# A change to a kernel

A Trainium2 kernel in raw Bass. Each change is traced through the code before it is run; then its result is given, and at the end why.

## The inputs

From the reference program:

~~~python
D_MODEL = 1024
BATCH = 1
SEQ = 2048
DEPTH = 1
DEC_BATCH = 8
DEC_SEQ = 1
PAST_LEN = 16384
PAGE_SIZE = 128
D_MIX = D_MODEL
W_A = D_MIX // 2
W_B = D_MIX - W_A
CHUNK = 128
H_A = 4
P_A = W_A // H_A
GROUP_B = 16
G_B = W_B // GROUP_B
N_STATE = 64
D_IN = 2 * W_A + W_B
N_EXPERTS = 16
N_EXPERT_GROUPS = 4
EXPERTS_PER_GROUP = N_EXPERTS // N_EXPERT_GROUPS
TOP_K = 2
D_FF_EXPERT = D_MODEL // 4
DEEPNORM_ALPHA = (2 * DEPTH) ** 0.25
DEEPNORM_BETA = (8 * DEPTH) ** -0.25
LN_EPS = 1e-5
DT_MIN = 1e-3
DT_MAX = 1e-1
kernel_name = "hymba_gmlp_s5_sharedrouter_moe_step"
~~~

The reference program's inputs, by name, type and shape:

~~~text
x_prompt: float32 [1, 2048, 1024]
x_sample: float32 [8, 1, 1024]
state_ssm_re: float32 [1, 8, 32, 64]
state_ssm_im: float32 [1, 8, 32, 64]
w_in: float32 [1, 1024, 1536]
w_out: float32 [1, 1024, 1024]
ln_v_g: float32 [1, 512]
ln_v_b: float32 [1, 512]
w_s: float32 [1, 4, 128, 128]
b_s: float32 [1, 4, 128]
ssm_a_re: float32 [1, 32, 64]
ssm_a_im: float32 [1, 32, 64]
ssm_log_dt: float32 [1, 32]
ssm_b_re: float32 [1, 32, 64, 16]
ssm_b_im: float32 [1, 32, 64, 16]
ssm_c_re: float32 [1, 32, 16, 64]
ssm_c_im: float32 [1, 32, 16, 64]
ssm_d: float32 [1, 32, 16]
w_glu: float32 [1, 32, 16, 16]
b_glu: float32 [1, 32, 16]
ln1_g: float32 [1, 1024]
ln1_b: float32 [1, 1024]
ln2_g: float32 [1, 1024]
ln2_b: float32 [1, 1024]
w_router: float32 [1024, 16]
router_bias: float32 [16]
w_gate: float32 [1, 16, 1024, 256]
w_up: float32 [1, 16, 1024, 256]
w_down: float32 [1, 16, 256, 1024]
~~~

## The kernel

This version passes the check below. Parts that the changes do not touch are left out, as marked.

~~~python
from contextlib import ExitStack, contextmanager
import concourse.bass as bass
from concourse import mybir
P = 128
F32 = mybir.dt.float32
# ... lines 6 to 11 stand in the diff
AX = mybir.AxisListType.X
D = 1024
KD = D // P
SEQ = 2048
NS = 8
WA = 512
FT = WA // P
HA = 4
G, Q, N = 32, 16, 64
PAIRS = G // 2
L = 16
HALF = L // 2
K = SEQ // L
SUP = 512
NSUP = SEQ // SUP
KS = SUP // L
CH = SEQ // P
E = 16
# ... lines 30 to 36 left out
class Place:
    END = 229344
    def __init__(self, nc, at):
        self.nc, self.at = nc, at
    def __call__(self, name, shape, dt=F32):
        size = 4
        for n in shape[1:]:
            size *= n
        assert self.at + size <= self.END, f"{name} ends at {self.at + size}"
        tensor = self.nc.alloc_sbuf_tensor_at(name, shape, dt, offset=self.at)
        self.at += -(-size // 32) * 32
        return tensor
class Chain:
    def __init__(self, engine, sem):
        self.engine, self.sem, self.n, self.base = engine, sem, 0, None
# ... lines 52 to 57 left out
    def mark(self, instruction):
        instruction.then_inc(self.sem, 1)
        self.n += 1
    def settle(self):
        self.engine.wait_ge(self.sem, self.value())
    def enter(self, i, per):
        self.before, self.per = self.n, per
        self.base, self.n = i * per + self.before, 0
    def leave(self, times):
        assert self.n == self.per, f"{self.n} steps an iteration, not {self.per}"
        self.base, self.n = None, self.before + times * self.per
def cmul(mul, add, sub, out_re, out_im, ar, ai, br, bi, t):
    return [(mul, t[0], ar, br), (mul, t[1], ai, bi), (mul, t[2], ar, bi), (mul, t[3], ai, br)], [
        (sub, out_re, t[0], t[1]), (add, out_im, t[2], t[3])]
def hybrid_step(nc, a, o):
    ctx = ExitStack()
    with ctx, nc.allow_non_contiguous_dma(reason="small parameters are laid out by state"):
        KB = 1024
        keep = Place(nc, 17408)
        def sb(name, shape, dt=F32, where=keep):
            return where(name, shape, dt)
# ... lines 79 to 82 left out
        def sems(names):
            return [phase_sem(n) for n in names.split()]
# ... lines 85 to 106 left out
        xts = sb("xts", [P, KD, NS])
# ... lines 108 to 110 left out
        base = keep.at
        pa = Place(nc, base)
        w_xs = sb("w_xs", [P, KD, WA], where=pa)
        xt = sb("xt", [P, KD, SEQ], where=pa)
# ... lines 115 to 124 left out
        craw = s_mat[:, 0, :].rearrange("p (m t n) -> p m t n", m=2, t=2)
        xsin = q_mat[0:NS].rearrange("p a b d q -> p (a b d q)")
# ... lines 127 to 133 left out
        with phase() as ph:
# ... lines 135 to 139 left out
            (id_zero, id_ready, w_v_in, xs_in, prm_in, b_in, c_in, d_in,
             xt_act, xt_dve, xs_prod, u_prod, xs_out, u_out, c_turned, c_copied, st_prod,
             st_out, kv_prod, kv_out, v_ready, q_ready, par3, sin1, lam_ready, cq_ready, ust_ready,
             dch, ach, gch, xsT_prod, xsT_out, k_stored, d_masked, kz, us_prod, us_out) = sems("""id_zero id_ready w_v_in
# ... lines 144 to 156 left out
            def _(sp):
                for c in range(4):
                    sp.dma_start(xin[:, c, :], x_rows[c * P:(c + 1) * P, :]).then_inc(load_x[c], 16)
                for f in range(FT):
                    for w, at in ((w_xs, 2 * WA), (w_u, 0)):
                        sp.dma_start(w[:, :, f * P:(f + 1) * P], w_in[:, :, at + f * P:at + (f + 1) * P]).then_inc(w_in_f[f], 16)
                def stores(s):
                    for f in range(FT):
                        sp.wait_ge(xs_out, s * FT + f + 1)
                        sp.dma_start(u_dram[f * P:(f + 1) * P, :, bass.ds(s * KS, KS)], ust[:, f]).then_inc(ust_stored[f], 16)
                        sp.wait_ge(st_out, s * 4 + f + 1)
                        sp.dma_start(sq_dram[s * 4 + f, :, 0, :], s_mat[:, f % 2, :]).then_inc(s_stored[f % 2], 16)
                with sp.Fori(0, NSUP - 1) as s:
                    for c in range(4):
                        sp.wait_ge(turned[c], s + 1)
                        sp.dma_start(xin[:, c, :], x_rows[bass.ds((s * 4 + 4 + c) * P, P), :]).then_inc(load_x[c], 16)
# ... lines 173 to 179 left out
                sp.dma_start(k_dram[2 * P:, :], tv[0:(HALF - 1) * Q].rearrange("p a b -> p (a b)")[:, 0:WA]).then_inc(k_stored, 16)
# ... lines 181 to 188 left out
            def _(gp):
# ... lines 190 to 193 left out
                gp.dma_start(braw[:, 0], bass.AP(tensor=a["ssm_b_re"].tensor, offset=0,
                             ap=[[Q, P], [2 * N * Q, PAIRS], [1, Q]])).then_inc(b_in, 16)
                gp.dma_start(braw[:, 1], bass.AP(tensor=a["ssm_b_im"].tensor, offset=0,
                             ap=[[Q, P], [2 * N * Q, PAIRS], [1, Q]])).then_inc(b_in, 16)
                gp.dma_start(d_row[:], bass.AP(tensor=a["ssm_d"].tensor, offset=0,
# ... lines 199 to 207 left out
                def q_pair(pair, b):
                    sh = [P, L, Q]
                    lr = lag_re[:, pair, :].unsqueeze(2).broadcast_to(sh)
                    li = lag_im[:, pair, :].unsqueeze(2).broadcast_to(sh)
                    cr = c_re[:, pair, :].unsqueeze(1).broadcast_to(sh)
                    cn = c_ni[:, pair, :].unsqueeze(1).broadcast_to(sh)
                    t = [tq[:, k, :].rearrange("p (d q) -> p d q", q=Q) for k in range(4)]
                    for k, (x, y) in enumerate([(cr, lr), (cn, li), (cn, lr), (cr, li)]):
                        ch.mark(gp.tensor_tensor(t[k], x, y, ALU.mult))
                    ch.settle()
                    gp.tensor_tensor(q_mat[:, b, 0], t[0], t[1], ALU.add).then_inc(q_ready, 1)
                    gp.tensor_tensor(q_mat[:, b, 1], t[2], t[3], ALU.subtract).then_inc(q_ready, 1)
# ... lines 220 to 224 left out
                with gp.Fori(0, PAIRS // 2 - 1) as i:
# ... lines 226 to 231 left out
                    ch.leave(PAIRS // 2 - 1)
            @block.scalar
            def _(act):
                act.dma_start(prm[:, 0, :], bass.AP(tensor=a["ssm_a_re"].tensor, offset=0,
                              ap=[[1, P], [P, PAIRS]])).then_inc(prm_in, 16)
                act.dma_start(prm[:, 1, :], bass.AP(tensor=a["ssm_a_im"].tensor, offset=0,
                              ap=[[1, P], [P, PAIRS]])).then_inc(prm_in, 16)
# ... lines 239 to 251 stand in the diff
                                   tp[0][:, :].rearrange("p (k n) -> p k n", k=4)).then_inc(xt_act, 1)
                def u_tile(s, f):
                    act.wait_ge(u_prod, s * FT + f + 1)
                    nc.scalar.activation(ya[:, f, bass.ds(s * SUP, SUP)], pu[f % 2][:, :],
# ... lines 256 to 261 stand in the diff
                act.wait_ge(c_turned, 1)
                pc = pst[:, :].rearrange("p (m c) -> p m c", m=2)
                nc.scalar.copy(c_re[:].rearrange("p a b -> p (a b)"), pc[:, 0, :]).then_inc(c_copied, 1)
                nc.scalar.mul(c_ni[:].rearrange("p a b -> p (a b)"), pc[:, 1, :], -1.0).then_inc(c_copied, 1)
                act.wait_ge(xsT_prod, 1)
                nc.scalar.copy(xts[:], tp[0][:, 0:KD * NS].rearrange("p (k n) -> p k n", n=NS)).then_inc(xsT_out, 1)
# ... lines 268 to 274 left out
                with act.Fori(1, NSUP - 1) as s:
# ... lines 276 to 279 left out
                nc.scalar.activation(us[:, 0, :], pu[0][0:NS, :], ACT.Gelu_apprx_tanh).then_inc(us_out, 1)
                for f in range(FT):
                    if f == FT - 1:
                        act.wait_ge(xs_prod, NSUP * FT)
                        act.dma_start(w_xs[:], w_in[:, :, WA:2 * WA]).then_inc(w_v_in, 16)
                    u_tile(NSUP - 1, f)
            @block.vector
            def _(dve):
# ... lines 288 to 290 left out
                def turned_x(s, c):
                    dve.wait_ge(turned[c], s + 1)
                    v.tensor_copy(xt[:, 4:8, bass.ds(s * SUP + c * P, P)],
# ... lines 294 to 335 left out
                have = 1
                while have < L:
                    sh = [P, have, PAIRS]
                    br, bi = (x[:, have, :].unsqueeze(1).broadcast_to(sh) for x in (p_re, p_im))
                    ar, ai = p_re[:, 1:have + 1, :], p_im[:, 1:have + 1, :]
# ... lines 341 to 365 left out
                sh = [P, PAIRS, Q]
# ... lines 367 to 381 left out
                def v_pair(pair, b):
                    sh = [P, L, Q]
                    lr, li = (x[:, pair, :].unsqueeze(2).broadcast_to(sh) for x in (lv_re, lv_im))
                    br, bi = (x[:, pair, :].unsqueeze(1).broadcast_to(sh) for x in (bb_re, bb_im))
# ... lines 386 to 389 left out
                    v.tensor_tensor(v_re[:, b], t[0], t[1], ALU.subtract).then_inc(v_ready, 1)
# ... lines 391 to 401 left out
                def results(s, f, first):
# ... lines 403 to 408 left out
                    v.tensor_copy(k_lag[:, :, bass.ds((s * 4 + f) * 2 * Q, 2 * Q)], pkv[:, :, :]).then_inc(kv_out, 1)
# ... lines 410 to 446 left out
            def _(pe):
# ... lines 448 to 471 left out
                def pair_mats(s, f, first):
# ... lines 473 to 485 left out
                    for h in range(2):
                        for m, (vm, cm) in enumerate(((v_re, cb_re), (v_im, cb_im))):
# ... lines 488 to 495 left out
                pe.wait_ge(c_in, 128)
                for m in range(2):
                    for h in range(2):
                        mm = t.transpose(pst[:, (2 * m + h) * P:(2 * m + h + 1) * P], craw[:, m, h, :], ident[:])
                mm.then_inc(c_turned, 1)
                pe.wait_ge(xs_in, 16)
                for k in range(KD):
                    mm = t.transpose(tp[0][:, k * NS:(k + 1) * NS], xsin[:, k * P:(k + 1) * P], ident[0:NS, 0:NS])
# ... lines 504 to 516 left out
                with pe.Fori(1, NSUP - 1) as s:
# ... lines 518 to 521 left out
                for w, banks, out in ((w_xs, pxs, xs_out), (w_u, pu, u_out)):
                    pe.wait_ge(out, (NSUP - 1) * FT)
                    for k in range(KD):
                        mm = t.matmul(banks[0][0:NS, :], xts[:, k, :], w[:, k, :], start=(k == 0), stop=(k == KD - 1))
# ... lines 526 to 530 left out
        pc = Place(nc, base + 80 * KB)
        cos_k, sin_k = sb("cos_k", [P, PAIRS, K], where=pc), sb("sin_k", [P, PAIRS, K], where=pc)
        us1 = sb("us1", [P, G, NS], where=Place(nc, Place.END - G * NS * 4))
        toep = sb("toep", [P, L, WA], where=pc)
        with phase() as ph:
            pt = Place(nc, base + 128 * KB)
            wst = sb("wst", [P, HA, P], where=pt)
# ... lines 538 to 541 left out
            vg = sb("vg", [P, 4, WA], where=pt)
            vn = sb("vn", [P, 4, WA], where=pt)
            wsr = vg[:, 3, :].rearrange("p (h m) -> p h m", h=HA)
            gt = k_lag
            st = sb("st", [P, 4, 6], where=pt)
            spare = sb("spare_b", [P, 1], where=pt)
            ag = sb("ag", [P, 4, 2], where=pt)
            rs = sb("rs", [P, 4, 2], where=pt)
# ... lines 550 to 556 stand in the diff
            assert pt.at <= Place.END - G * NS * 4
            pv = [ph.enter_context(nc.psum_tensor(f"pv{i}", [P, WA], F32)) for i in range(2)]
            pg = [ph.enter_context(nc.psum_tensor(f"pg{i}", [P, HA, P], F32)) for i in range(2)]
            pw = ph.enter_context(nc.psum_tensor("pw", [P, HA, P], F32))
            pr = ph.enter_context(nc.psum_tensor("pr", [P, HA, P], F32))
            psv = ph.enter_context(nc.psum_tensor("psv", [NS, WA], F32))
# ... lines 563 to 571 stand in the diff
            def _(sp):
                sp.dma_start(wsr, a["w_s"][0].rearrange("h l m -> l h m")).then_inc(ws_in, 16)
                sp.dma_start(bs_row[:], bass.AP(tensor=a["b_s"].tensor, offset=0,
                             ap=[[0, P], [P, HA], [1, P]])).then_inc(row_in, 16)
                sp.dma_start(gs_row, bass.AP(tensor=a["ln_v_g"].tensor, offset=0, ap=[[0, NS], [1, WA]])).then_inc(smp_in, 16)
# ... lines 577 to 582 stand in the diff
                sp.wait_ge(vs_set, 1)
                sp.dma_start(o["v_sample"][0, :, 0, :], vs[:]).then_inc(vs_stored, 16)
                sp.wait_ge(vs_stored, 16)
# ... lines 586 to 629 stand in the diff
                    ch.mark(v.tensor_tensor(tw[:, 1], xi, xi, ALU.mult))
                    ch.mark(v.tensor_tensor(tw[:, 2], xr, xi, ALU.mult))
                    ch.settle()
                    ch.mark(v.tensor_tensor(yr, tw[:, 0], tw[:, 1], ALU.subtract))
                    ch.mark(v.tensor_scalar(yi, tw[:, 2], 2.0, None, ALU.mult))
                    ch.settle()
                    unit_length(yr, yi)
                def unit_length(yr, yi):
                    ch.mark(v.tensor_tensor(tw[:, 0], yr, yr, ALU.mult))
                    ch.mark(v.tensor_tensor(tw[:, 1], yi, yi, ALU.mult))
                    ch.settle()
                    ch(v.tensor_tensor(tw[:, 0], tw[:, 0], tw[:, 1], ALU.add))
                    ch(v.tensor_scalar(tw[:, 0], tw[:, 0], -0.5, 1.5, ALU.mult, ALU.add))
                    ch.mark(v.tensor_tensor(yr, yr, tw[:, 0], ALU.mult))
                    ch.mark(v.tensor_tensor(yi, yi, tw[:, 0], ALU.mult))
                    ch.settle()
                for _ in range(4):
                    dst = (w16[:, cur, 0, :], w16[:, cur, 1, :])
                    square(*src, *dst)
                    src, cur = dst, 1 - cur
# ... lines 650 to 667 stand in the diff
                        square(*src, *dst)
                        src, cur = dst, 1 - cur
                v.memset(tw[:, 3], 0.0).then_inc(tables_set, 1)
                dve.wait_ge(rowsum, 1)
                dve.wait_ge(row_in, 16)
                dve.wait_ge(col_in, 32)
                for h in range(HA):
# ... lines 675 to 677 left out
                def normalise(src, n, b, var, rstd, ready, out):
                    ch.mark(v.bn_stats(st[0:n, b, :], src))
                    ch.settle()
                    v.memset(spare[:], 0.0)
                    ch(v.bn_aggr(ag[0:n, b, :], st[0:n, b, :]))
                    v.tensor_scalar(rs[0:n, b, 0:1], ag[0:n, b, 1:2], EPS, None, ALU.add).then_inc(var, 1)
                    dve.wait_ge(rstd, ready)
                    return v.tensor_scalar(out, src, ag[0:n, b, 0:1], rs[0:n, b, 1:2], ALU.subtract, ALU.mult)
                def norm_tile(c, b, first=False):
                    dve.wait_ge(v_gelu, c + 1)
                    if not first:
                        dve.wait_ge(gate_prod, c - 3)
                    normalise(vg[:, b, :], P, b, var_set, rstd_set, c + 1, vn[:, b, :]).then_inc(v_norm, 1)
                def gate_tile(c, b):
                    dve.wait_ge(gate_prod, c + 1)
                    for h in range(HA):
                        ch.mark(v.scalar_tensor_tensor(gt[:, b % 2, h * P:(h + 1) * P], pg[b % 2][:, h, :], g_col[:, h:h + 1],
                                                       gate_b[:, h, :], ALU.mult, ALU.add))
                    ch.settle()
                    part = ya[:, :, bass.ds(c * P, P)]
# ... lines 698 to 709 stand in the diff
                ch(v.tensor_tensor(vs[:], vs[:], gs_row, ALU.mult))
                v.tensor_tensor(vs[:], vs[:], bs8[:], ALU.add).then_inc(vs_set, 1)
                dve.wait_ge(vs_set, 1)
                for h in range(HA):
                    ch.mark(v.tensor_scalar(mixs[:, 0, h * P:(h + 1) * P], vs[:, h * P:(h + 1) * P],
                                            w00[:, 0, h:h + 1], w00[:, 1, h:h + 1], ALU.mult, ALU.add))
                ch.settle()
                v.tensor_tensor(mixs[:, 0, :], mixs[:, 0, :], us[:, 0, :], ALU.mult).then_inc(mixa_set, 1)
                for c in range(CH - 4, CH):
                    gate_tile(c, c % 4)
                dve.wait_ge(w_turned, 2)
                v.tensor_copy(mixs_t[:, 0:FT, :], pmt[:, :].rearrange("p (f s) -> p f s", s=NS)).then_inc(mixa_set, 1)
            @block.tensor
            def _(pe):
                t = nc.tensor
                def gate(c):
                    pe.wait_ge(v_norm, c + 1)
                    if c >= 2:
                        pe.wait_ge(gated, c - 1)
                    for h in range(HA):
                        mm = t.matmul(pg[c % 2][:, h, :], vn[:, c % 4, h * P:(h + 1) * P], wst[:, h, :], start=True, stop=True)
                    mm.then_inc(gate_prod, 1)
                for c in range(CH + LAG):
                    if c == 2:
                        pe.wait_ge(ws_in, 16)
# ... lines 735 to 749 stand in the diff
                        pe.wait_ge(ones_set, 2)
                        t.matmul(pr[:, :, :].rearrange("p h l -> p (h l)"), ones[:], wst[:].rearrange("p h l -> p (h l)"),
                                 start=True, stop=True).then_inc(rowsum, 1)
                    if c >= LAG:
                        gate(c - LAG)
                pe.wait_ge(mixa_set, 1)
                for f in range(FT):
                    mm = t.transpose(pmt[:, f * NS:(f + 1) * NS], mixs[:, 0, f * P:(f + 1) * P], ident[0:NS, 0:NS])
                mm.then_inc(w_turned, 1)
        yb = sb("yb", [P, FT, SEQ], where=Place(nc, base))
        w_out = sb("w_out", [P, KD, D], where=Place(nc, base + 32 * KB))
        w_out_in = nc.alloc_semaphore("w_out_in")
        with phase() as ph:
            PS = 4
            ps_ = Place(nc, base + 32 * KB)
            umat = sb("umat", [P, PS, 2, 2, K + NS], where=ps_)
# ... lines 766 to 768 left out
            ps_.at = base + 64 * KB
            hst = sb("hst", [P, 2, 2, K + 1], where=ps_)
            pt = Place(nc, base + 128 * KB)
            ytok = sb("ytok", [P, L, 8, Q], where=pt)
            pt.at = base + 144 * KB
            h_rows = sb("h_rows", [NS, 2, G * N], where=Place(nc, base + 128 * KB))
            rot = sb("rot", [P, 8, K], where=pt)
# ... lines 776 to 779 left out
            ys_row = sb("ys_row", [NS, WA], where=ps_)
            assert ps_.at <= base + 80 * KB
# ... lines 782 to 792 left out
            (wg_in, wg_set, col_in, s_prod, y_prod, w_rot, h_set, bus_set, y_gelu, y_turned, yb_set,
             glu_prod, glu_sig, glu_set, cdch, h0_in, h0_turned, h0_set, hs_set, ys_prod, ys_set, ys_gelu, ys_turned,
             ys_copied, gs_prod, gs_sig, mix_set, st_turned, st_copied, out_stored, fin_set, fin_turned,
             fin_copied, v_zero) = sems("""wg_in wg_set c_col_in s_prod y_prod w_rot h_set bus_set
# ... lines 797 to 804 left out
            def _(sp):
                def u_view(pair, h, g):
                    return u_dram[bass.ds((pair * 2 + g) * Q, Q), h * HALF:(h + 1) * HALF, :].rearrange("q j k -> j q k")
                def load(pair, b):
                    for h in range(2):
                        for g in range(2):
                            sp.dma_start(umat[:, b, h, g, 0:K], u_view(pair, h, g)).then_inc(pair_in[b], 16)
                    sp.dma_start(umat[:, b, 1, :, K:K + NS], us1[:, bass.ds(pair * 2, 2), :]).then_inc(pair_in[b], 16)
# ... lines 813 to 832 left out
            def _(gp):
                gp.dma_start(wglu[:], bass.AP(tensor=a["w_glu"].tensor, offset=0,
                             ap=[[Q, P], [P * Q, FT], [1, Q]])).then_inc(wg_in, 16)
                gp.dma_start(bglu[:], bass.AP(tensor=a["b_glu"].tensor, offset=0, ap=[[1, P], [P, FT]])).then_inc(col_in, 16)
                gp.dma_start(d8, bass.AP(tensor=a["ssm_d"].tensor, offset=0, ap=[[0, NS], [1, WA]])).then_inc(col_in, 16)
                gp.wait_ge(wg_in, 16)
                gp.tensor_copy(wbd, wglu[:].unsqueeze(2).broadcast_to([P, FT, 8, Q])).then_inc(wg_set, 1)
# ... lines 840 to 846 left out
            def _(act):
                def quad(i):
                    for b in range(4):
                        act.wait_ge(y_prod, i * 4 + b + 1)
                        for g in range(2):
                            nc.scalar.activation(ytok[:, :, 2 * b + g, :], py[b % 2][g][:, 0],
                                                 ACT.Gelu_apprx_tanh).then_inc(y_gelu, 1)
# ... lines 854 to 859 left out
                act.wait_ge(col_in, 32)
# ... lines 861 to 866 left out
                nc.scalar.activation(mixs[:, 1, :], ys_row[:, 0:WA], ACT.Gelu_apprx_tanh).then_inc(ys_gelu, 1)
                act.wait_ge(ys_turned, 1)
                nc.scalar.copy(yts[:, 0], pst[1][:, 0, 0:FT * NS].rearrange("p (f s) -> p f s", s=NS)).then_inc(ys_copied, 1)
# ... lines 870 to 874 left out
            def _(dve):
# ... lines 876 to 880 left out
                def scan_pair(pair, b, first):
# ... lines 882 to 887 left out
                    v.tensor_copy(bus[:, :, pair, :], pst[b][:, :, K:K + NS]).then_inc(bus_set, 1)
                    ch.settle()
                    ch.mark(v.tensor_tensor(t[4], t[0], t[1], ALU.add))
                    v.tensor_tensor(t[5], t[2], t[3], ALU.subtract).then_inc(w_rot, 1)
# ... lines 892 to 904 left out
                    v.tensor_tensor(hst[:, b, 1, 1:K + 1], t[2], t[3], ALU.add).then_inc(h_set, 1)
# ... lines 906 to 928 left out
                sh = [P, PAIRS, NS]
# ... lines 930 to 938 left out
                dve.wait_ge(col_in, 32)
# ... lines 940 to 949 left out
            def _(pe):
                t = nc.tensor
                def states(pair, slot, first, count):
# ... lines 953 to 957 left out
                    for r in range(2):
                        for g in range(2):
                            lhs = [smat[:, slot, h, r, g * N:(g + 1) * N] for h in range(2)]
# ... lines 961 to 1040 left out
        TILES = CH + 1
# ... lines 1042 to 1044 left out
        with phase() as ph:
# ... lines 1046 to 1051 left out
            mixt = [sb(f"mixt_{n}", [P, 2, KD, P], F32R, where=pt) for n in ("high", "low")]
# ... lines 1053 to 1059 left out
            rs = sb("rs1", [P, 2, 2], where=pt)
# ... lines 1061 to 1065 left out
            (row_in, half_set, wo_low, wo_low_dve, wo_high, wo_masked, mix_masked, mix_high, mix_low, o_prod, z_set, var_set, rstd_set, x1_set, ax1_set, x1_turned, x1t_act,
             x1t_dve, r_prod, r_set, sc_zero, ddch) = sems("""row1_in half_set wo_low wo_low_dve wo_high wo_masked mix_masked mix_high mix_low o_prod z_set var1_set
# ... lines 1068 to 1077 left out
            def _(sp):
                for b in range(2):
                    sp.dma_start(z[:, b, :], a["x_prompt"][0, b * P:(b + 1) * P, :]).then_inc(z_in[b], 16)
                for dst, name in ((g1_row, "ln1_g"), (b1_row, "ln1_b")):
                    sp.dma_start(dst[:], bass.AP(tensor=a[name].tensor, offset=0, ap=[[0, P], [1, D]])).then_inc(row_in, 16)
                sp.dma_start(w_r[:], a["w_router"].rearrange("(k p) e -> p k e", p=P)).then_inc(row_in, 16)
# ... lines 1084 to 1089 left out
                with sp.Fori(0, CH // 2 - 1) as i:
                    for b in range(2):
                        sp.wait_ge(x1_set, i * 2 + b + 1)
                        sp.dma_start(z[:, b, :], a["x_prompt"][0, bass.ds((i * 2 + 2 + b) * P, P), :]).then_inc(z_in[b], 16)
                        stores(i * 2 + b, b)
                sp.wait_ge(x1_set, CH - 1)
                sp.dma_start(z[0:NS, 0, :], a["x_sample"][:, 0, :]).then_inc(z_in[0], 16)
# ... lines 1097 to 1099 left out
                sp.dma_start(x1_dram[SEQ:, :], x1[0:NS, 0, :]).then_inc(x1_stored[0], 16)
                sp.wait_ge(ax1_set, CH + 1)
                sp.dma_start(acc_dram[SEQ:SEQ + NS, :], ax1[0:NS, 0, :]).then_inc(ax1_stored[0], 16)
                sp.dma_start(acc_dram[SEQ + NS:, :], ax1[:, 1, :]).then_inc(ax1_stored[1], 16)
# ... lines 1104 to 1108 left out
            def _(gp):
# ... lines 1110 to 1112 left out
                def low(c, b, n=P):
                    gp.wait_ge(mix_masked, c * 2 + 2)
                    for h, src in enumerate(mixer(c)):
                        part = slice(h * FT, (h + 1) * FT)
                        gp.tensor_tensor(mixt[1][:, b, part, 0:n], src, mix_bits[:, b, part, 0:n].bitcast(F32),
                                         ALU.subtract).then_inc(mix_low, 1)
                def root(c, b, n=P):
                    gp.wait_ge(var_set, c + 1)
                    gp.tensor_tensor(rs[0:n, b, 1:2], rs[0:n, b, 0:1], neg_half[0:n], ALU.pow).then_inc(rstd_set, 1)
                low(0, 0)
                for k in range(1, KD, 2):
                    gp.wait_ge(wo_masked, k + 1)
                    gp.tensor_tensor(wo[1][:, k, :], w_out[:, k, :], wo_bits[:, k, :].bitcast(F32), ALU.subtract).then_inc(wo_low, 1)
# ... lines 1126 to 1135 left out
            def _(act):
                def high(c, b, n=P):
                    act.wait_ge(mix_low, c * 2 + 2)
                    nc.scalar.copy(mixt[0][:, b, :, 0:n], mix_bits[:, b, :, 0:n].bitcast(F32)).then_inc(mix_high, 1)
                def tile(c, b, half, n=P):
# ... lines 1141 to 1147 left out
                    nc.scalar.copy(x1t[:, b, 0:4, 0:n], ptr[0][:, :, 0:n]).then_inc(x1t_act, 1)
# ... lines 1149 to 1153 left out
                for k in range(KD):
                    act.wait_ge((wo_low_dve, wo_low)[k % 2], k // 2 + 1)
                    nc.scalar.copy(wo[0][:, k, :], wo_bits[:, k, :].bitcast(F32)).then_inc(wo_high, 1)
# ... lines 1157 to 1175 left out
            def _(dve):
                v = nc.vector
                ch = Chain(dve, ddch)
                def mask(c, b, first, n=P):
                    if not first:
                        dve.wait_ge(o_prod, c - 1)
                    for h, src in enumerate(mixer(c)):
                        v.tensor_scalar(mix_bits[:, b, h * FT:(h + 1) * FT, 0:n], src.bitcast(I32), HIGH, None,
                                        ALU.bitwise_and).then_inc(mix_masked, 1)
                def norm(c, b, first, half, n=P):
                    dve.wait_ge(z_in[b], (half + 1) * 16)
                    dve.wait_ge(o_prod, c + 1)
                    for m in range(2):
                        cols = slice(m * SUP, (m + 1) * SUP)
                        v.scalar_tensor_tensor(z[0:n, b, cols], z[0:n, b, cols], ALPHA, po[b][m][0:n, :], ALU.mult,
# ... lines 1191 to 1194 left out
                    ch.settle()
                    v.memset(spare[:], 0.0)
                    ch(v.bn_aggr(ag[0:n, b, :], st[0:n, b]))
                    v.tensor_scalar(rs[0:n, b, 0:1], ag[0:n, b, 1:2], EPS, None, ALU.add).then_inc(var_set, 1)
# ... lines 1199 to 1202 left out
                    ch(v.scalar_tensor_tensor(z[0:n, b, :], z[0:n, b, :], ag[0:n, b, 0:1], g1_row[0:n, :], ALU.subtract, ALU.mult))
                    dve.wait_ge(rstd_set, c + 1)
                    v.scalar_tensor_tensor(x1[0:n, b, :], z[0:n, b, :], rs[0:n, b, 1:2], b1_row[0:n, :], ALU.mult,
# ... lines 1206 to 1211 left out
                mask(0, 0, True)
                dve.wait_ge(w_out_in, 16)
                for k in range(KD):
                    v.tensor_scalar(wo_bits[:, k, :], w_out[:, k, :].bitcast(I32), HIGH, None,
                                    ALU.bitwise_and).then_inc(wo_masked, 1)
                    if k % 2 == 0:
                        dve.wait_ge(wo_masked, k + 1)
                        v.tensor_tensor(wo[1][:, k, :], w_out[:, k, :], wo_bits[:, k, :].bitcast(F32), ALU.subtract).then_inc(wo_low_dve, 1)
                mask(1, 1, True)
                dve.wait_ge(row_in, 48)
                for b in range(2):
                    mask(2 + b, b, False)
# ... lines 1224 to 1226 left out
                for b in range(2):
                    mask(4 + b, b, False)
                    norm(2 + b, b, False, 1)
                    turn(1 + b, 1 - b, b == 0)
                with dve.Fori(2, CH // 2 - 1) as i:
                    ch.enter(i - 2, 8)
                    for b in range(2):
                        mask(i * 2 + 2 + b, b, False)
                        norm(i * 2 + b, b, False, i)
                        turn(i * 2 + b - 1, (b + 1) % 2)
                    ch.leave(CH // 2 - 3)
                mask(CH, 0, False, NS)
# ... lines 1239 to 1245 left out
            def _(pe):
                t = nc.tensor
                def out(c, b, first, start=False, n=P):
                    pe.wait_ge(mix_high, c + 1)
                    if not first:
                        pe.wait_ge(z_set, c * 2 - 2)
                    for m in range(2):
# ... lines 1253 to 1259 stand in the diff
                def turn(c, b, first, n=P):
                    pe.wait_ge(x1_set, c + 1)
                    if not first:
                        pe.wait_ge(x1t_act, c)
                        pe.wait_ge(x1t_dve, c)
                    for k in range(KD):
# ... lines 1266 to 1275 left out
                pe.wait_ge(row_in, 48)
# ... lines 1277 to 1285 left out
                with pe.Fori(2, CH // 2) as i:
# ... lines 1287 to 1296 left out
        ROWS = SEQ + NS
        NT = (2 * ROWS + E * (P - 1)) // P
# ... lines 1299 to 1301 left out
        with phase() as ph:
            pt = Place(nc, base)
            def tmp(name, shape, dt=F32):
                return sb(name, shape, dt, where=pt)
            bi, m1, oh1, oh2, msk, tot, pos, bas = (tmp(n, [P, TILES, E]) for n in
                                                    ("bi", "m1", "oh1", "oh2", "msk", "tot", "pos", "bas"))
# ... lines 1308 to 1312 left out
            posi, posj = tmp("posi", [P, TILES], I32), tmp("posj", [P, TILES], I32)
# ... lines 1314 to 1343 left out
            (nothing_set, consts, rb_in, oh_set, cnt_prod, tables_set, hot_set, list_prod, lists_set, w_dma, weights_ready,
             edch, gi_set, si_set, x_turned, xt_act, xt_dve, gu_prod, silu_set, h_set, h_turned, ht_set, d_prod, yo_act,
             yo_dve, added, te_set) = sems("""nothing_set consts rb_in oh_set cnt_prod tables_set2 hot_set list_prod
# ... lines 1347 to 1369 left out
            def _(gp):
                io = dict(allow_small_or_imprecise_dtypes=True)
                gp.dma_start(rb[:], bass.AP(tensor=a["router_bias"].tensor, offset=0, ap=[[0, P], [1, E]])).then_inc(rb_in, 16)
# ... lines 1373 to 1391 left out
                def gather(i, b, first):
# ... lines 1393 to 1395 left out
                    gp.tensor_copy(gi[:, b:b + 1], g_idx[:, bass.ds(i, 1)]).then_inc(gi_set, 1)
# ... lines 1397 to 1400 left out
                def add(i, b, first):
                    if not first:
                        gp.wait_ge(added, i * 16)
                    gp.tensor_copy(si[:, b:b + 1], s_idx[:, bass.ds(i, 1)]).then_inc(si_set, 1)
# ... lines 1405 to 1424 left out
            def _(dve):
# ... lines 1426 to 1438 left out
                def first_max(x, weight, out, n):
                    sh = [P, TILES, n]
# ... lines 1441 to 1503 left out
                for k in range(2):
                    sh, st_ = [P, TILES, P], [P, TILES, NT]
# ... lines 1506 to 1511 left out
                    tt(hot, hot, id1[:].unsqueeze(2).broadcast_to(st_), ALU.mult).then_inc(hot_set, 1)
# ... lines 1513 to 1557 left out
            def _(act):
                def turn(i):
                    act.wait_ge(x_turned, i + 1)
                def turn_b(i, b):
                    act.wait_ge(x_turned, i + 1)
                    nc.scalar.copy(xgt[:, b, 0:4, :], pt_x[0][:, :, :]).then_inc(xt_act, 1)
# ... lines 1564 to 1572 left out
                def result(i, b, first):
# ... lines 1574 to 1576 left out
                    nc.scalar.copy(yo[:, b, 0:SUP], pd[0][:, :]).then_inc(yo_act, 1)
# ... lines 1578 to 1660 left out
        with phase() as ph:
            pt = Place(nc, base)
            SL = 4
# ... lines 1664 to 1668 left out
            rs = sb("rs2", [P, SL, 2], where=pt)
            nh, spare = sb("nh", [P, 1], where=pt), sb("spare_g", [P, 1], where=pt)
            (row_in, nh_set, var_set, rstd_set, centred, scaled, out_set, gdch) = sems("""row2_in nh_set var2_set rstd2_set centred
# ... lines 1672 to 1676 left out
            def _(sp):
                for dst, name in ((g2_row, "ln2_g"), (b2_row, "ln2_b")):
                    sp.dma_start(dst[:], bass.AP(tensor=a[name].tensor, offset=0, ap=[[0, P], [1, D]])).then_inc(row_in, 16)
                for b in range(SL):
                    sp.dma_start(zi[:, b, :], acc_dram[b * P:(b + 1) * P, :]).then_inc(acc_in[b], 16)
                with sp.Fori(0, CH // SL - 1) as i:
                    for b in range(SL):
                        sp.wait_ge(scaled, i * SL + b + 1)
                        sp.dma_start(zi[:, b, :], acc_dram[bass.ds((i * SL + SL + b) * P, P), :]).then_inc(acc_in[b], 16)
                sp.wait_ge(scaled, CH - SL + 1)
                sp.dma_start(zi[0:NS, 0, :], acc_dram[SEQ:SEQ + NS, :]).then_inc(acc_in[0], 16)
            @block.scalar
            def _(act):
                def scale(c, b, turn, n=P):
                    act.wait_ge(centred, c + 1)
                    act.wait_ge(rstd_set, c + 1)
                    if not (isinstance(turn, int) and turn == 0):
                        act.wait_ge(y_stored[b], turn * 16)
                    nc.scalar.mul(zo[0:n, b, :], zi[0:n, b, :], rs[0:n, b, 1:2]).then_inc(scaled, 1)
                def store(c, b):
                    act.wait_ge(out_set, c + 1)
                    act.dma_start(o["y_prompt"][0, bass.ds(c * P, P), :], zo[:, b, :]).then_inc(y_stored[b], 16)
# ... lines 1699 to 1715 left out
            def _(gp):
                gp.memset(nh[:], -0.5).then_inc(nh_set, 1)
                gp.wait_ge(nh_set, 1)
                gp.wait_ge(row_in, 32)
                def root(c, b, n=P):
                    gp.wait_ge(var_set, c + 1)
                    gp.tensor_tensor(rs[0:n, b, 1:2], rs[0:n, b, 0:1], nh[0:n], ALU.pow).then_inc(rstd_set, 1)
# ... lines 1723 to 1737 left out
            def _(dve):
                v = nc.vector
                ch = Chain(dve, gdch)
                def norm(c, b, turn, n=P):
# ... lines 1742 to 1749 left out
                    v.tensor_scalar(rs[0:n, b, 0:1], ag[0:n, b, 1:2], EPS, None, ALU.add).then_inc(var_set, 1)
                    v.scalar_tensor_tensor(zi[0:n, b, :], zi[0:n, b, :], ag[0:n, b, 0:1], g2_row[0:n, :], ALU.subtract,
                                           ALU.mult).then_inc(centred, 1)
                dve.wait_ge(row_in, 32)
# ... lines 1754 to 1777 left out
~~~

## The check

Each version is built for the chip and then run in the instruction-level simulator with its race detector on. The run must end, and the outputs must be finite and agree with the reference within bounds. A version can fail by a data race, a semaphore race, a deadlock, NaN or inf, wrong values, a read of memory that it has not written, or a refusal by the build. The simulator fills memory that was never written with NaN and refuses most reads of bytes that still belong to an earlier tile.

## Change 1, to the kernel above

~~~diff
--- before.py
+++ after.py
@@ -6,6 +6,7 @@
 I32 = mybir.dt.int32
 F32R = mybir.dt.float32r
 HIGH = -4096
+PARTS = ((0, 0), (0, 1), (1, 0))
 U32 = mybir.dt.uint32
 ACT = mybir.ActivationFunctionType
 ALU = mybir.AluOpType
@@ -239,13 +240,6 @@
                 for h in range(2):
                     act.dma_start(prm[h * N:(h + 1) * N, 2, :], bass.AP(tensor=a["ssm_log_dt"].tensor, offset=h,
                                   ap=[[0, N], [2, PAIRS]])).then_inc(prm_in, 16)
-                for m, name in enumerate(("ssm_c_re", "ssm_c_im")):
-                    for t in range(2):
-                        for h in range(2):
-                            act.dma_start(craw[:, m, t, h * N:(h + 1) * N],
-                                          bass.AP(tensor=a[name].tensor, offset=(t * 16 + h) * Q * N,
-                                                  ap=[[2 * Q * N, 8], [N, Q], [1, N]])).then_inc(c_in, 16)
-                act.dma_start(xsin[:], a["x_sample"][:, 0, :]).then_inc(xs_in, 16)
                 def turned_x(s, c):
                     act.wait_ge(turned[c], s + 1)
                     nc.scalar.copy(xt[:, 0:4, bass.ds(s * SUP + c * P, P)],
@@ -256,6 +250,13 @@
                                          ACT.Gelu_apprx_tanh).then_inc(u_out, 1)
                 for c in range(4):
                     turned_x(0, c)
+                for m, name in enumerate(("ssm_c_re", "ssm_c_im")):
+                    for t in range(2):
+                        for h in range(2):
+                            act.dma_start(craw[:, m, t, h * N:(h + 1) * N],
+                                          bass.AP(tensor=a[name].tensor, offset=(t * 16 + h) * Q * N,
+                                                  ap=[[2 * Q * N, 8], [N, Q], [1, N]])).then_inc(c_in, 16)
+                act.dma_start(xsin[:], a["x_sample"][:, 0, :]).then_inc(xs_in, 16)
                 act.wait_ge(par3, 2)
                 nc.scalar.activation(unit[:, 1, :], tm[:, 6, :], ACT.Sin).then_inc(sin1, 1)
                 nc.scalar.activation(unit[:, 0, :], tm[:, 7, :], ACT.Sin).then_inc(sin1, 1)
@@ -550,7 +551,16 @@
             half_n = sb("half_n", [P, 1], where=pt)
             w16 = sb("w16", [P, 2, 2, PAIRS], where=pt)
             tw = sb("tw", [P, 4, PAIRS], where=pt)
-            tb = toep[:, 0:2 * 4].rearrange("p a b -> p (a b)").rearrange("p (t c k) -> p t c k", t=4, c=PAIRS)
+            pl = Place(nc, base + 96 * KB)
+            wv_bits = sb("wv_bits", [P, KD, WA], I32, where=Place(nc, pl.at))
+            wv = [sb("wv_high", [P, KD, WA], F32R, where=pl), sb("wv_low", [P, KD, WA], F32R, where=Place(nc, base))]
+            x_bits = sb("x_bits", [P, 2, KD, P], I32, where=Place(nc, pl.at))
+            x_high, x_low = sb("x_high", [P, 2, KD, P], F32R, where=pl), sb("x_low", [P, KD, SEQ], F32R, where=Place(nc, base + 16 * KB))
+            TB = K // 4
+            tb = sb("tb", [P, 4, PAIRS, TB], where=pl)
+            assert pl.at <= base + 128 * KB
+            xs_bits = sb("xs_bits", [P, KD, NS], I32, where=Place(nc, pt.at))
+            xs_part = [sb(f"xs_{n}", [P, KD, NS], F32R, where=pt) for n in ("high", "low")]
             gs_row, bs8 = mixs[:, 1, :], sb("bs8", [NS, WA], where=pt)
             w00 = sb("w00", [NS, 2, HA], where=pt)
             vs = sb("vs", [NS, WA], where=pt)
@@ -563,9 +573,11 @@
             pmt = ph.enter_context(nc.psum_tensor("pmt", [P, 4 * NS], F32))
             (ws_in, row_in, col_in, smp_in, ones_set, w_turned, w_copied, w_masked, rowsum, gate_b_set, v_prod, v_gelu,
              var_set, rstd_set, v_norm, gate_prod, gated, toep_in, bdch, vs_prod, vs_gelu, vs_var, vs_rstd, vs_set,
-             mixa_set, vs_stored, tables_set, us_zero, us_in) = sems("""ws_in row_in col_in smp_in ones_set w_turned w_copied w_masked rowsum
+             mixa_set, vs_stored, tables_set, us_zero, us_in,
+             wv_masked, wv_low, wv_low_dve, wv_high, x_masked, x_low_set, x_high_set, xs_masked, xs_low_set, xs_high_set) = sems("""ws_in row_in col_in smp_in ones_set w_turned w_copied w_masked rowsum
              gate_b_set v_prod v_gelu var_set rstd_set v_norm gate_prod gated toep_in bdch vs_prod vs_gelu vs_var
-             vs_rstd vs_set mixa_set vs_stored tables_set us_zero us_in""")
+             vs_rstd vs_set mixa_set vs_stored tables_set us_zero us_in
+             wv_masked wv_low wv_low_dve wv_high x_masked x_low_set x_high_set xs_masked xs_low_set xs_high_set""")
             LAG = 3
             block = ph.enter_context(nc.Block())
             @block.sync
@@ -577,6 +589,7 @@
                 sp.dma_start(bs8[:], bass.AP(tensor=a["ln_v_b"].tensor, offset=0, ap=[[0, NS], [1, WA]])).then_inc(smp_in, 16)
                 sp.dma_start(w00[:, 0, :], bass.AP(tensor=a["w_s"].tensor, offset=0, ap=[[0, NS], [P * P, HA]])).then_inc(smp_in, 16)
                 sp.dma_start(w00[:, 1, :], bass.AP(tensor=a["b_s"].tensor, offset=0, ap=[[0, NS], [P, HA]])).then_inc(smp_in, 16)
+                sp.wait_ge(v_prod, CH)
                 sp.wait_ge(tables_set, 1)
                 for j in range(L):
                     sp.dma_start(toep[:, j, :], k_dram[(L - 1 - j) * Q:(L - 1 - j) * Q + P, :]).then_inc(toep_in, 16)
@@ -586,44 +599,99 @@
                 sp.wait_ge(toep_in, L * 16)
             @block.gpsimd
             def _(gp):
+                def x_lows(c, b):
+                    gp.wait_ge(x_masked, c + 1)
+                    cols = bass.ds(c * P, P)
+                    gp.tensor_tensor(x_low[:, :, cols], xt[:, :, cols], x_bits[:, b % 2].bitcast(F32),
+                                     ALU.subtract).then_inc(x_low_set, 1)
                 gp.dma_start(g_col[:], bass.AP(tensor=a["ln_v_g"].tensor, offset=0, ap=[[1, P], [P, HA]])).then_inc(col_in, 16)
                 gp.dma_start(b_col[:], bass.AP(tensor=a["ln_v_b"].tensor, offset=0, ap=[[1, P], [P, HA]])).then_inc(col_in, 16)
+                x_lows(0, 0)
+                for k in range(1, KD, 2):
+                    gp.wait_ge(wv_masked, k + 1)
+                    gp.tensor_tensor(wv[1][:, k, :], w_xs[:, k, :], wv_bits[:, k, :].bitcast(F32), ALU.subtract).then_inc(wv_low, 1)
+                x_lows(1, 1)
+                gp.wait_ge(xs_masked, 1)
+                gp.tensor_tensor(xs_part[1][:], xts[:], xs_bits[:].bitcast(F32), ALU.subtract).then_inc(xs_low_set, 1)
                 gp.memset(us1[:], 0.0).then_inc(us_zero, 1)
                 gp.wait_ge(us_zero, 1)
                 for n in range(NS):
                     gp.dma_start(us1[P - Q:P, :, n], us_dram[n].rearrange("(g q) -> q g", q=Q)).then_inc(us_in, 16)
                 gp.memset(ones[:], 1.0).then_inc(ones_set, 1)
                 gp.memset(half_n[:], -0.5).then_inc(ones_set, 1)
+                x_lows(2, 2)
                 gp.wait_ge(w_copied, 1)
                 gp.affine_select(out=wst[:], in_=wst[:], compare_op=ALU.is_ge, fill=0.0, base=0,
                                  pattern=[[0, HA], [1, P]], channel_multiplier=-1).then_inc(w_masked, 1)
                 gp.wait_ge(ones_set, 2)
-                with gp.Fori(0, CH // 4) as i:
+                def root(c, b):
+                    gp.wait_ge(var_set, c + 1)
+                    gp.tensor_tensor(rs[:, b, 1:2], rs[:, b, 0:1], half_n[:], ALU.pow).then_inc(rstd_set, 1)
+                x_lows(3, 3)
+                x_lows(4, 4)
+                for b in range(4):
+                    root(b, b)
+                with gp.Fori(0, CH // 4 - 2) as i:
                     for b in range(4):
-                        gp.wait_ge(var_set, i * 4 + b + 1)
-                        gp.tensor_tensor(rs[:, b, 1:2], rs[:, b, 0:1], half_n[:], ALU.pow).then_inc(rstd_set, 1)
+                        x_lows(i * 4 + 5 + b, 1 + b)
+                        root(i * 4 + 4 + b, b)
+                for b in range(4):
+                    if b < 3:
+                        x_lows(CH - 3 + b, 1 + b)
+                    root(CH - 4 + b, b)
                 gp.wait_ge(vs_var, 1)
                 gp.tensor_tensor(rs[0:NS, 0, 1:2], rs[0:NS, 0, 0:1], half_n[0:NS], ALU.pow).then_inc(vs_rstd, 1)
                 gp.wait_ge(us_in, NS * 16)
             @block.scalar
             def _(act):
-                act.wait_ge(w_turned, 1)
-                nc.scalar.copy(wst[:], pw[:, :, :]).then_inc(w_copied, 1)
-                def gelus(i, first):
+                def x_highs(c, b):
+                    act.wait_ge(x_low_set, c + 1)
+                    nc.scalar.copy(x_high[:, b % 2], x_bits[:, b % 2].bitcast(F32)).then_inc(x_high_set, 1)
+                def gelu(c, b, first):
+                    act.wait_ge(v_prod, c + 1)
+                    if not first:
+                        act.wait_ge(v_norm, c - 3)
+                    nc.scalar.activation(vg[:, b, :], pv[b % 2][:, :], ACT.Gelu_apprx_tanh).then_inc(v_gelu, 1)
+                x_highs(0, 0)
+                for k in range(KD):
+                    act.wait_ge((wv_low_dve, wv_low)[k % 2], k // 2 + 1)
+                    nc.scalar.copy(wv[0][:, k, :], wv_bits[:, k, :].bitcast(F32)).then_inc(wv_high, 1)
+                x_highs(1, 1)
+                act.wait_ge(xs_low_set, 1)
+                nc.scalar.copy(xs_part[0][:], xs_bits[:].bitcast(F32)).then_inc(xs_high_set, 1)
+                for b in range(4):
+                    gelu(b, b, True)
+                    x_highs(b + 2, b)
+                    if b == 1:
+                        act.wait_ge(w_turned, 1)
+                        nc.scalar.copy(wst[:], pw[:, :, :]).then_inc(w_copied, 1)
+                with act.Fori(1, CH // 4 - 1) as i:
                     for b in range(4):
-                        act.wait_ge(v_prod, i * 4 + b + 1)
-                        if not first:
-                            act.wait_ge(v_norm, i * 4 + b - 3)
-                        nc.scalar.activation(vg[:, b, :], pv[b % 2][:, :], ACT.Gelu_apprx_tanh).then_inc(v_gelu, 1)
-                gelus(0, True)
-                with act.Fori(1, CH // 4) as i:
-                    gelus(i, False)
+                        gelu(i * 4 + b, b, False)
+                        x_highs(i * 4 + b + 2, b)
+                for b in range(4):
+                    gelu(CH - 4 + b, b, False)
+                    if b < 2:
+                        x_highs(CH - 2 + b, b)
                 act.wait_ge(vs_prod, 1)
                 nc.scalar.activation(vs[:], psv[:, :], ACT.Gelu_apprx_tanh).then_inc(vs_gelu, 1)
             @block.vector
             def _(dve):
                 v = nc.vector
                 ch = Chain(dve, bdch)
+                def mask(c, b, first=False):
+                    if not first:
+                        dve.wait_ge(v_prod, c - 1)
+                    v.tensor_scalar(x_bits[:, b % 2], xt[:, :, bass.ds(c * P, P)].bitcast(I32), HIGH, None,
+                                    ALU.bitwise_and).then_inc(x_masked, 1)
+                mask(0, 0, True)
+                for k in range(KD):
+                    v.tensor_scalar(wv_bits[:, k, :], w_xs[:, k, :].bitcast(I32), HIGH, None, ALU.bitwise_and).then_inc(wv_masked, 1)
+                    if k % 2 == 0:
+                        dve.wait_ge(wv_masked, k + 1)
+                        v.tensor_tensor(wv[1][:, k, :], w_xs[:, k, :], wv_bits[:, k, :].bitcast(F32), ALU.subtract).then_inc(wv_low_dve, 1)
+                mask(1, 1, True)
+                v.tensor_scalar(xs_bits[:], xts[:].bitcast(I32), HIGH, None, ALU.bitwise_and).then_inc(xs_masked, 1)
                 src, cur = (unit[:, 0, :], unit[:, 1, :]), 0
                 def square(xr, xi, yr, yi):
                     ch.mark(v.tensor_tensor(tw[:, 0], xr, xr, ALU.mult))
@@ -650,18 +718,23 @@
                 ch.mark(v.memset(cos_k[:, :, 0:1], 1.0))
                 ch.mark(v.memset(sin_k[:, :, 0:1], 0.0))
                 ch.settle()
+                mask(2, 2)
                 have = 1
                 while have < K:
-                    sh = [P, PAIRS, have]
-                    br, bi = (x.unsqueeze(2).broadcast_to(sh) for x in src)
-                    t = [tb[:, k, :, 0:have] for k in range(4)]
-                    ar, ai = cos_k[:, :, 0:have], sin_k[:, :, 0:have]
-                    for k, (x, y) in enumerate([(ar, br), (ai, bi), (ar, bi), (ai, br)]):
-                        ch.mark(v.tensor_tensor(t[k], x, y, ALU.mult))
-                    ch.settle()
-                    ch.mark(v.tensor_tensor(cos_k[:, :, have:2 * have], t[0], t[1], ALU.subtract))
-                    ch.mark(v.tensor_tensor(sin_k[:, :, have:2 * have], t[2], t[3], ALU.add))
-                    ch.settle()
+                    for at in range(0, have, TB):
+                        n = min(have, TB)
+                        sh = [P, PAIRS, n]
+                        br, bi = (x.unsqueeze(2).broadcast_to(sh) for x in src)
+                        t = [tb[:, k, :, 0:n] for k in range(4)]
+                        ar, ai = cos_k[:, :, at:at + n], sin_k[:, :, at:at + n]
+                        for k, (x, y) in enumerate([(ar, br), (ai, bi), (ar, bi), (ai, br)]):
+                            ch.mark(v.tensor_tensor(t[k], x, y, ALU.mult))
+                        ch.settle()
+                        ch.mark(v.tensor_tensor(cos_k[:, :, have + at:have + at + n], t[0], t[1], ALU.subtract))
+                        ch.mark(v.tensor_tensor(sin_k[:, :, have + at:have + at + n], t[2], t[3], ALU.add))
+                        ch.settle()
+                    if have in (4, 32):
+                        mask(3 if have == 4 else 4, 3 if have == 4 else 4)
                     have *= 2
                     if have < K:
                         dst = (w16[:, cur, 0, :], w16[:, cur, 1, :])
@@ -698,12 +771,18 @@
                     v.tensor_tensor(part, gt[:, b % 2, :].rearrange("p (h l) -> p h l", h=HA), part, ALU.mult).then_inc(gated, 1)
                 for c in range(4):
                     norm_tile(c, c, True)
-                with dve.Fori(0, CH // 4 - 1) as i:
+                with dve.Fori(0, CH // 4 - 2) as i:
                     ch.enter(i, 4 * 6)
                     for b in range(4):
+                        mask(i * 4 + 5 + b, 1 + b)
                         gate_tile(i * 4 + b, b)
                         norm_tile(i * 4 + 4 + b, b)
-                    ch.leave(CH // 4 - 1)
+                    ch.leave(CH // 4 - 2)
+                for b in range(4):
+                    if b < 3:
+                        mask(CH - 3 + b, 1 + b)
+                    gate_tile(CH - 8 + b, b)
+                    norm_tile(CH - 4 + b, b)
                 dve.wait_ge(vs_gelu, 1)
                 dve.wait_ge(smp_in, 64)
                 ch(normalise(vs[:], NS, 0, vs_var, vs_rstd, 1, vs[:]))
@@ -735,15 +814,23 @@
                         for h in range(HA):
                             mm = t.transpose(pw[:, h, :], wsr[:, h, :], ident[:])
                         mm.then_inc(w_turned, 1)
+                        pe.wait_ge(xs_high_set, 1)
                         for k in range(KD):
-                            mm = t.matmul(psv[:, :], xts[:, k, :], w_xs[:, k, :], start=(k == 0), stop=(k == KD - 1))
+                            for x, w in PARTS:
+                                mm = t.matmul(psv[:, :], xs_part[x][:, k, :], wv[w][:, k, :], start=(k == 0 and x + w == 0),
+                                              stop=(k == KD - 1 and x == 1))
                         mm.then_inc(vs_prod, 1)
                     if c < CH:
                         if c >= 2:
                             pe.wait_ge(v_gelu, c - 1)
+                        pe.wait_ge(x_high_set, c + 1)
                         for k in range(KD):
-                            mm = t.matmul(pv[c % 2][:, :], xt[:, k, c * P:(c + 1) * P], w_xs[:, k, :],
-                                          start=(k == 0), stop=(k == KD - 1))
+                            if c == 0:
+                                pe.wait_ge(wv_high, k + 1)
+                            for x, w in PARTS:
+                                lhs = x_low[:, k, c * P:(c + 1) * P] if x else x_high[:, c % 2, k, :]
+                                mm = t.matmul(pv[c % 2][:, :], lhs, wv[w][:, k, :], start=(k == 0 and x + w == 0),
+                                              stop=(k == KD - 1 and x == 1))
                         mm.then_inc(v_prod, 1)
                     if c == 2:
                         pe.wait_ge(w_masked, 1)
@@ -1253,7 +1340,7 @@
                         for k in range(KD):
                             if start and m == 0:
                                 pe.wait_ge(wo_high, k + 1)
-                            for x, w in ((0, 0), (0, 1), (1, 0)):
+                            for x, w in PARTS:
                                 mm = t.matmul(po[b][m][0:n, :], mixt[x][:, b, k, 0:n], wo[w][:, k, m * SUP:(m + 1) * SUP],
                                               start=(k == 0 and x + w == 0), stop=(k == KD - 1 and x == 1))
                     mm.then_inc(o_prod, 1)
~~~

### Trace

1. The hunks, in order.
 - Constants: `PARTS = ((0, 0), (0, 1), (1, 0))`.
 - First phase, scalar queue: the eight `craw` loads (`c_in`) and the `xsin` load (`xs_in`) move behind `turned_x(0, c)` for c = 0..3.
 - Second phase, memory: `wv_bits`, `wv`, `x_bits`, `x_high`, `x_low`, `tb` (now half its former length), `xs_bits`, `xs_part`.
 - Second phase, semaphores: ten new ones.
 - SP: `wait_ge(v_prod, CH)` before the `toep` loads.
 - GpSimd: `x_lows`, odd `wv[1]` rows, `xs_part[1]`, `root` split from its loop.
 - Scalar: `x_highs`, `wv[0]`, `xs_part[0]`, and the `wst` copy moved inside the first four gelus.
 - Vector: `mask`, `wv_bits`, even `wv[1]` rows, `xs_bits`, table doubling in pieces of TB = 32, loop bounds.
 - PE: three-term products into `pv` and `psv`.
 - Last hunk: the literal tuple becomes `PARTS`.

2. Moved loads. Does PE wait on `c_in` before it produces `turned[0..3]`, which would now be a cycle? The PE lines before `pe.wait_ge(c_in, 128)` are partly left out. The printed lines still decide it. The `xsin` transposes write `tp[0]`, which Scalar copies out only after all four `turned_x(0, c)`, themselves reads of `tp[0]`. Since the version before the change is correct, the four x turns must precede the `xsin` transposes. No x turn stands between `wait_ge(c_in, 128)` and those transposes, so the turns precede the `c_in` wait. Counts: 8 x 16 = 128 and 16. This closes.

3. Memory. `w_xs` is 8 x 512 x 4 = 16 KiB at `base`; `xt` is 64 KiB at +16, ending at +80. `cos_k` and `sin_k` take +80 to +96. `wv_bits`/`wv_high` share +96 to +112, `x_bits`/`x_high` share +112 to +120, and `tb` (4 x 16 x 32 x 4 = 8 KiB) takes +120 to +128. The assert at +128 holds exactly. `wv_low` lies on `w_xs` and `x_low` on `xt`, element for element, so the in-place subtractions touch the same addresses. `xs_part` adds only 512 bytes to `pt`, whose full total cannot be formed from the printed lines.

4. `toep` covers +96 to +128. Can its DMA overwrite `wv_high`, `x_high` or `tb` in use? SP waits `v_prod` at 16 and `tables_set`. The `psv` matmuls come at c = 2, and the Trainium skill's TensorE page says MATMULs complete in program order, so the sixteenth `v_prod` covers them. `tables_set` follows the last use of `tb`. Closed.

5. Weights. Vector masks row k into `wv_bits`, incrementing `wv_masked`. Even rows are subtracted on Vector after `wait_ge(wv_masked, k + 1)`, odd rows on GpSimd after the same wait. Scalar waits `wv_low_dve` or `wv_low` at k // 2 + 1: k = 0 needs 1, k = 1 needs 1, k = 7 needs 4. Four increments exist on each. Then the copy rounds `wv_bits` into `wv_high` in place. PE waits `wv_high` k + 1 at c = 0. Neither GpSimd nor Scalar touches PSUM here except through Scalar's gelu and `wst` copy, which is legal.

6. First tiles of x. `mask(0)` gives `x_masked` 1, `x_lows(0)` gives `x_low_set` 1, `x_highs(0)` gives `x_high_set` 1. Likewise 2 for tile 1. PE finishes `v_prod` 1 and 2. Vector runs its squares, then `mask(2, 2)` waits `v_prod` >= 1, which implies that slot 0 of `x_bits`/`x_high` was read by GpSimd, Scalar and PE. So `x_masked` reaches 3 and the slot reuse is ordered.

7. GpSimd after the weights: `x_lows(1, 1)`, `xs_part[1]`, `us1` work, `ones`, `half_n`, then `x_lows(2, 2)`, bringing `x_low_set` to 3. Next is `gp.wait_ge(w_copied, 1)`, then the `affine_select`, and only later `x_lows(3, 3)`. Thus `x_low_set` cannot exceed 3 until `w_copied` is 1.

8. Scalar after `xs_part[0]`, in the loop over b:
 - b = 0: `gelu(0, 0, True)` needs `v_prod` 1, met. `x_highs(2, 0)` needs `x_low_set` >= 3, met.
 - b = 1: `gelu(1, 1, True)` needs `v_prod` 2, met. `x_highs(3, 1)` executes `act.wait_ge(x_low_set, 4)`.
 - Only after that, `if b == 1:` waits `w_turned` and issues `nc.scalar.copy(wst[:], pw[:, :, :]).then_inc(w_copied, 1)`.

9. Does some other increment break the circle? The printed increments of `x_low_set` are all in `x_lows`: calls 0, 1 and 2 precede the `w_copied` wait, call 3 follows it. `xs_low_set` is a separate semaphore. The printed increment of `w_copied` is the one copy on Scalar. Scalar therefore waits for GpSimd's fourth `x_lows`, and GpSimd waits for Scalar's copy. Each wait stands ahead of the other's release on its own in-order stream. The cycle does not depend on timing. Before the change the copy was Scalar's first act in this phase, so the dependency did not exist.

10. What the others do meanwhile. PE at c = 2 gets `ws_in`, turns `w_s` into `pw`, forms `psv`, sees `v_gelu` >= 1 and `x_high_set` >= 3, and reaches `v_prod` 3. It then stops at `pe.wait_ge(w_masked, 1)`, which GpSimd would supply. Vector does `mask(3)` (`v_prod` 2) and `mask(4)` (`v_prod` 3), builds its tables, sets `tables_set`, and stops at `rowsum`, which PE gives after `w_masked`. SP stays at `v_prod` 16. Nothing can advance.

11. Remaining places, briefly. The table pieces write `have + at` to `have + at + n`: for have = 64, at = 0 and 32, filling 64..127 from 0..63. The steady masks go c = 5..12 in two trips, then 13..15, in total 16 with the first five. GpSimd: five, then 5..12, then 13..15, also 16. Scalar: 0 and 1, then 2..5, 6..13, then 14 and 15. The Vector chain gains no marked step from `mask`, so 24 an iteration stands. Gate and norm tails cover tiles 8..11 and 12..15. The accumulation flags open at k = 0, `(0, 0)` only, and close at k = 7, `(1, 0)`. These hold, but are never reached in full.

12. Weighing. No printed line shows an earlier build refusal, and the first phase still runs through. The second phase stops on every schedule: Scalar at `x_low_set` >= 4 before it copies `wst`, GpSimd at `w_copied` >= 1 before it makes the fourth low part. The forecast is a deadlock.

Verdict before the run: it deadlocks (chance of passing: 3 in 100).

### Result

The version deadlocked.

~~~text
DeadlockException: Deadlock detected!
simulate(): machine quiescent with 12 timeline(s) still parked — deadlock:
  Core 0: PL waits for ACT, ACT waits for PL.
  The program has branches, so an instruction said to be still to come may never run.
  Core 0: PL is stuck at I-1860 (TensorScalarAffineSelect, kernel.py:624): w_copied (Sem106) is 0 and must be >= 1. ACT I-1983 (TensorCopy, kernel.py:667) would add 1, but comes 1 instruction after I-1981, where ACT is stuck.
  Core 0: ACT is stuck at I-1981 (TensorCopy, kernel.py:649): x_low_set (Sem134) is 3 and must be >= 4. PL I-1863 (TensorTensor, kernel.py:605) would add 1, but comes 2 instructions after I-1860, where PL is stuck; 8 more instructions would add to it.
  Core 0: SP is stuck at I-1806 (EventSemaphore, just before kernel.py:595): v_prod (Sem110) is 3 and must be >= 16. PE I-2810 (Matmul
~~~

## Trying a fix

Step 9 names this circle: PL at I-1860 needs `w_copied` 1, while ACT at I-1981 needs `x_low_set` 4 against 3. The `wst` copy must precede `x_highs(3, 1)`; moving it there depends on neither later tile. The message is cut at PE.

~~~diff
--- before.py
+++ after.py
@@ -662,8 +662,8 @@
                 for b in range(4):
                     gelu(b, b, True)
-                    x_highs(b + 2, b)
                     if b == 1:
                         act.wait_ge(w_turned, 1)
                         nc.scalar.copy(wst[:], pw[:, :, :]).then_inc(w_copied, 1)
+                    x_highs(b + 2, b)
                 with act.Fori(1, CH // 4 - 1) as i:
                     for b in range(4):
~~~

PE gives `w_turned` at c = 2 before it waits for the third high part, so Scalar can copy `wst`; GpSimd then masks it and reaches `x_lows(3, 3)`. Counts stay unchanged, and `gelu(3, 3, True)` still follows the turn that reads `wsr`. Steady waits look acyclic. The remaining risk is a race or left-out line beyond the old stopping point, smaller than the evidence for a pass. Chance of passing: 88 in 100.

The patched version passed the check.

The run confirms that the circle is gone and, in the simulator, that nothing behind it fails the check; the patched version was not run on a chip. The patch cures the fault by reordering existing lines, and no wait or count changes. It gives up no overlap: `x_highs(3, 1)` now comes behind the wait for `w_turned` and the `wst` copy, but its fourth `x_low_set` could never arrive before that copy. The try's "must precede" is too strict: moving `x_lows(3, 3)` ahead of `gp.wait_ge(w_copied, 1)` would also open this circle, though that was not run. No other hunk was tested alone.

## Why change 1 failed

The deciding rule is that, across in-order streams, no engine may wait for an increment that another engine issues only after waiting for the first engine's later instruction. That the change broke it follows from the order of the semaphore waits in the code. Before the change, the `wst` copy stood at the head of Scalar's stream in this phase, behind `w_turned` alone. A chip would hang too: the debugging page of the Trainium skill names an unsatisfiable set of semaphore waits as a cause of hangs.

The trace in hindsight. The forecast of a deadlock was right, and steps 7 to 9 decided it. Step 10's "reaches `v_prod` 3" is also confirmed by SP's line.

Step 2 inferred the order of PE's x turns from printed lines around left-out ones. The stop in the second phase shows that the moved loads caused no deadlock in the first.

The space doubt left in step 3 is settled too, since the kernel was built. Step 11's tails were not reached in the failing run; the patched version has the same lines, ran through them and passed.

To carry over. When a change puts a new wait ahead of an existing producer in an engine's stream, count how many increments the other engine can issue before its own wait on that producer.
